# A change to a kernel

A Trainium2 kernel in Tile. Each change is traced through the code before it is run; then its result is given, and at the end why.

## The inputs

From the reference program:

~~~python
D_MODEL = 1024
BATCH = 1
SEQ = 1024
DEPTH = 1
PLE_DIM = 256
D_POOL = D_MODEL // 2
POOL_WINDOWS = (2, 4, 8, 16)
N_POOL_GROUPS = len(POOL_WINDOWS)
POOL_GROUP_DIM = D_POOL // N_POOL_GROUPS
SB_HEADS = 8
SB_HEAD_DIM = 64
D_SB = SB_HEADS * SB_HEAD_DIM
Q_BLOCK = 128
D_FF = ((8 * D_MODEL // 3 + 255) // 256) * 256
D_IN = D_POOL + 3 * D_SB + 2 * D_MODEL
RMS_EPS = 1e-6
kernel_name = "hybrid_pool_stickbreaking_gated_block"
_drawn_inputs = setup_inputs
def setup_inputs(seed: int = 0) -> dict:
    key = jax.random.key(seed)
    ks = jax.random.split(key, 20)
    f32 = jnp.float32
    def nrm(k, shape, fan_in):
        return jax.random.normal(k, shape, f32) * (fan_in ** -0.5)
    def gain(k, shape):
        return jnp.ones(shape, f32) + 0.02 * jax.random.normal(k, shape, f32)
    return {
        "x": jax.random.normal(ks[0], (BATCH, SEQ, D_MODEL), f32),
        "p": jax.random.normal(ks[1], (DEPTH, BATCH, SEQ, PLE_DIM), f32),
        "norm_mix": gain(ks[2], (DEPTH, D_MODEL)),
        "w_in": nrm(ks[3], (DEPTH, D_MODEL, D_IN), D_MODEL),
        "w_pool": nrm(ks[4], (DEPTH, N_POOL_GROUPS, POOL_GROUP_DIM, POOL_GROUP_DIM), POOL_GROUP_DIM),
        "pool_scale": gain(ks[5], (DEPTH, D_POOL)),
        "w_branch_a": nrm(ks[6], (DEPTH, D_POOL, D_MODEL), D_POOL),
        "w_branch_b": nrm(ks[7], (DEPTH, D_SB, D_MODEL), D_SB),
        "w_out": nrm(ks[8], (DEPTH, D_MODEL, D_MODEL), D_MODEL),
        "norm_ffn": gain(ks[9], (DEPTH, D_MODEL)),
        "w_ffn_gate": nrm(ks[10], (DEPTH, D_MODEL, D_FF), D_MODEL),
        "w_ffn_up": nrm(ks[11], (DEPTH, D_MODEL, D_FF), D_MODEL),
        "w_ffn_down": nrm(ks[12], (DEPTH, D_FF, D_MODEL), D_FF),
        "norm_ple": gain(ks[13], (DEPTH, D_MODEL)),
        "w_ple_gate": nrm(ks[14], (DEPTH, D_MODEL, D_MODEL), D_MODEL),
        "w_ple_proj": nrm(ks[15], (DEPTH, PLE_DIM, D_MODEL), PLE_DIM),
        "norm_final": gain(ks[16], (D_MODEL,)),
    }
def setup_inputs(seed=0):
    import zlib
    import numpy as np
    out = dict(_drawn_inputs(seed))
    spreads = {}
    factors = {'norm_mix': 4.624,
     'pool_scale': 6.54,
     'norm_ffn': 14.136,
     'norm_ple': 200.0,
     'norm_final': 23.438,
     'w_ple_gate': 23.144,
     'p': 8.0,
     'w_ple_proj': 8.0}
    for name, (base, spread) in spreads.items():
        noise = np.random.default_rng([zlib.crc32(name.encode()), seed]).standard_normal(out[name].shape)
        drawn = base * np.exp(spread * noise) if base else spread * noise
        out[name] = __import__('jax').numpy.asarray(drawn.astype(out[name].dtype))
    for name, factor in factors.items():
        out[name] = (out[name] * factor).astype(out[name].dtype)
    return out
~~~

## The kernel

This version passes the check below. Parts that the changes do not touch are left out, as marked.

~~~python
from contextlib import ExitStack
import concourse.bass as bass
import concourse.tile as tile
from concourse import mybir
from concourse.masks import make_identity
from concourse._compat import with_exitstack
F32 = mybir.dt.float32
F32R = mybir.dt.float32r
I32 = mybir.dt.int32
AF = mybir.ActivationFunctionType
ALU = mybir.AluOpType
PSUM = bass.MemoryType.PSUM
DRAM = bass.MemoryType.DRAM
P = 128
S = 1024
D = 1024
KT = D // P
DFF = 2816
FT = DFF // P
H = 8
HD = 64
EPS = 1e-6
HALF = 512
WINDOWS = (2, 4, 8, 16)
LAG = 1
AVLAG = 2
ATB = 7
NPT = 3
FILL_BIAS = 2
FILL_A = 0.8
FILL_END = 8
WARM = 8
EMB = (4, 3, 2, 2)
NEV = 8
NRAW = 6
DOWN = ("b11", "b21", "t2", "t1", "t3", "b22", "t4")
@with_exitstack
def hybrid_block(ctx, tc, xT, pT, gains, pscale, w_u, w_qk, w_v, w_ga, w_gb, w_pool, w_a, w_b,
                 w_out, w_gate, w_up, w_down, w_pg, w_pp, out):
    nc = tc.nc
    def pool(name, bufs=1, **kw):
        return tc.tile_pool(name=name, bufs=bufs, reuse_waits="tile", **kw)
    const = ctx.enter_context(pool("const"))
    dram = ctx.enter_context(tc.tile_pool(name="dram", bufs=1, space=DRAM))
    g_sb = const.tile([P, 4 * KT], F32, name="g_sb")
    nc.sync.dma_start(g_sb, gains)
    ones = const.tile([P, P], F32, name="ones")
    nc.vector.memset(ones, 1.0 / D)
    warm = const.tile([P, 1], F32, name="warm")
    nc.scalar.copy(warm, ones[:, :1])
    ident = const.tile([P, P], F32, name="ident")
    ps_sb = const.tile([P, 4], F32, name="ps_sb")
    rcnt = const.tile([P, 16], F32, name="rcnt")
    def gain(n, kt):
        return g_sb[:, n * KT + kt:n * KT + kt + 1]
    def hs(h):
        return slice(h * HALF, (h + 1) * HALF)
    def weight(src, cols):
        raw = wp.tile([P, D], F32, name="wraw")
        hi = wp.tile([P, D], F32R, name="whi")
        lo = wp.tile([P, D], F32R, name="wlo")
        nc.sync.dma_start(raw[:, :cols], src)
        for c in range(0, cols, HALF):
            cs = slice(c, c + HALF)
            split(hi[:, cs], lo[:, cs], raw[:, cs])
        return hi, lo
    def mm3(ps, w, x, first, last, onto=False):
        nc.tensor.matmul(ps, w[0], x[0], start=first, stop=False, skip_group_check=onto)
        nc.tensor.matmul(ps, w[0], x[1], start=False, stop=False, skip_group_check=onto)
        nc.tensor.matmul(ps, w[1], x[0], start=False, stop=last, skip_group_check=onto)
    def col(w, k):
        return w[0][:, k * P:(k + 1) * P], w[1][:, k * P:(k + 1) * P]
    def part(x, sl):
        return x[0][:, sl], x[1][:, sl]
    def steps(ps, w, x, sl, n=KT):
        for k in range(n):
            mm3(ps, col(w, k), part(x[k], sl), k == 0, k == n - 1)
            yield
    def project(ps, w, x, sl, n=KT):
        for _ in steps(ps, w, x, sl, n):
            pass
    def split(hi, lo, src, eng=None):
        nc.scalar.copy(hi, src)
        (eng or nc.vector).tensor_sub(lo, src, hi)
    def split_gain(hi, lo, src, g):
        nc.scalar.activation(hi, src, AF.Copy, scale=g)
        nc.vector.scalar_tensor_tensor(lo, src, g, hi, ALU.mult, ALU.subtract)
    def inv_rms(ps, acc, n, y):
        for t in range(n):
            nc.tensor.matmul(ps[:, t:t + 1], acc[:, t * P:(t + 1) * P], ones[:, :1], start=True, stop=True)
        a = const.tile([P, KT], F32, name="nrm_a", bufs=2)[:, :n]
        t = const.tile([P, KT], F32, name="nrm_t", bufs=2)[:, :n]
        nc.vector.tensor_scalar(a, ps[:, :n], EPS, None, ALU.add)
        nc.vector.tensor_scalar(y.bitcast(I32), a.bitcast(I32), -0.5, float(0x5f3759df), ALU.mult, ALU.add)
        for _ in range(3):
            nc.vector.tensor_mul(t, a, y)
            nc.vector.scalar_tensor_tensor(t, t, -0.5, y, ALU.mult, ALU.mult)
            nc.vector.scalar_tensor_tensor(y, t, 1.5, y, ALU.add, ALU.mult)
    def diagonal(diag, y, n):
        for t in range(n):
            nc.vector.tensor_scalar(diag[:, t * P:(t + 1) * P], ident, y[:, t:t + 1], float(D), ALU.mult, ALU.mult)
    def stat(psp, acc, n, diag):
        y = const.tile([P, KT], F32, name="nrm_y", bufs=2)[:, :n]
        inv_rms(psp.tile([P, HALF], F32, name="mm"), acc, n, y)
        diagonal(diag, y, n)
        return diag
    def spread(psp, diag, n):
        ps = psp.tile([P, HALF], F32, name="mm")[:, :n * P]
        nc.tensor.matmul(ps, ones, diag, start=True, stop=True)
        return ps
    def new_pair():
        return xhp.tile([P, S], F32R, name="xs"), xhp.tile([P, S], F32R, name="xs")
    def move(dst, src):
        nc.sync.dma_start(*(x.bitcast(F32) if x.dtype == F32R else x for x in (dst, src)))
    scr = lambda name, shape, dt=F32: dram.tile(shape, dt, name=name)
    d_q = [scr(f"d_q{i}", [2, P, S]) for i in range(4)]
# ... lines 117 to 120 left out
    d_g = [scr(f"d_g{i}", [P, S]) for i in range(KT)]
    d_e = [scr(f"d_e{i}", [P, S]) for i in range(KT)]
    d_o = {i: {n: scr(f"d_{n}{i}", [P, S]) for n in DOWN} for i in range(1, FT // 2 - 1)}
    d_l = [[scr(f"d_l{e}{h}", [P, S]) for h in range(2)] for e in range(2)]
    icol = const.tile([P, KT], F32, name="icol")
    ph1 = ctx.enter_context(ExitStack())
    p1c = ph1.enter_context(pool("p1c"))
    inv = p1c.tile([P, S], F32, name="inv")
# ... lines 129 to 136 left out
    u = [up.tile([P, S], F32, name=f"u{g}") for g in range(4)]
    xs = []
    wu = []
    with pool("start") as st:
        acc = st.tile([P, S], F32, name="acc")
        ps = ps8.tile([P, HALF], F32, name="mm")
        for _ in range(WARM):
            nc.tensor.matmul(ps[:, :P], ones, ones, start=True, stop=True)
        banks = [[ps8.tile([P, HALF], F32, name="mm") for _ in range(2)] for _ in range(3)]
        for k in range(KT):
            xt = st.tile([P, S], F32, name="xt", bufs=3)
            w = st.tile([P, HALF], F32, name="wraw", bufs=3)
            wh = st.tile([P, HALF], F32R, name=f"wuh{k}")
            wl = st.tile([P, HALF], F32R, name=f"wul{k}")
            pair = new_pair()
            if k == 0:
                nc.sync.dma_start(xt[:, hs(0)], xT[k][:, hs(0)])
                nc.sync.dma_start(w, w_u[k])
                nc.sync.dma_start(xt[:, hs(1)], xT[k][:, hs(1)])
                make_identity(nc, ident)
                split_gain(*part(pair, hs(0)), xt[:, hs(0)], gain(0, k))
                split(wh, wl, w)
                split_gain(*part(pair, hs(1)), xt[:, hs(1)], gain(0, k))
            else:
                nc.sync.dma_start(xt, xT[k])
                nc.sync.dma_start(w, w_u[k])
                split_gain(*pair, xt, gain(0, k))
                split(wh, wl, w)
            xs.append(pair)
            wu.append((wh, wl))
            for h in range(2):
                for m in range(3):
                    mm3(banks[m][h], col(wu[k], m), part(xs[k], hs(h)), k == 0, k == KT - 1)
            if k == 0:
                nc.scalar.activation(acc, xt, AF.Square)
            else:
                sq = st.tile([P, S], F32, name="sqx", bufs=2)
                nc.scalar.activation(sq, xt, AF.Square)
                nc.gpsimd.tensor_tensor(acc, acc, sq, ALU.add)
        nc.sync.dma_start(ps_sb, pscale)
        for c in range(1, 16):
            nc.gpsimd.memset(rcnt[:, 15 - c:16 - c], 1.0 / c)
        inv_rms(ps8.tile([P, HALF], F32, name="mm"), acc, KT, icol)
        dg = [st.tile([P, HALF], F32, name="diag", bufs=2) for _ in range(2)]
        for h in range(2):
            diagonal(dg[h], icol[:, 4 * h:4 * h + 4], 4)
        b3 = []
        for h in range(2):
            ps3 = ps8.tile([P, HALF], F32, name="mm")
            for k in range(KT):
                mm3(ps3, col(wu[k], 3), part(xs[k], hs(h)), k == 0, k == KT - 1)
                if k == 4:
                    nc.scalar.copy(inv[:, hs(h)], spread(ps8, dg[h], 4))
            b3.append(ps3)
            if h == 0:
                for m in range(3):
                    nc.vector.tensor_mul(u[m][:, hs(0)], banks[m][0], inv[:, hs(0)])
        for m in range(3):
            nc.vector.tensor_mul(u[m][:, hs(1)], banks[m][1], inv[:, hs(1)])
        for h in range(2):
            nc.vector.tensor_mul(u[3][:, hs(h)], b3[h], inv[:, hs(h)])
    def to_qk(pool, psp, i):
        dst = d_q[i] if i < 4 else d_k[i - 4]
        w = weight(w_qk[i], D)
        yield
        for h in range(2):
            ps = psp.tile([P, HALF], F32, name="mm")
            yield from steps(ps, w, xs, hs(h))
            f = tmp.tile([P, HALF], F32, name="ev")
            hi = pool.tile([P, HALF], F32R, name="evh")
            lo = pool.tile([P, HALF], F32R, name="evl")
            nc.vector.tensor_mul(f, ps, inv[:, hs(h)])
            split(hi, lo, f)
            move(dst[0, :, hs(h)], hi)
            move(dst[1, :, hs(h)], lo)
# ... lines 212 to 215 left out
    raw = abp.tile([P, 4 * P], F32, name="wpraw")
    wph = abp.tile([P, 4 * P], F32R, name="wph")
    wpl = abp.tile([P, 4 * P], F32R, name="wpl")
    nc.sync.dma_start(raw, w_pool)
    split(wph, wpl, raw)
    def pool_mix(g, w):
        cur, step = u[g], 1
        while step < w:
            nxt = abp.tile([P, S], F32, name="win", bufs=2)
# ... lines 225 to 227 left out
        po = abp.tile([P, S], F32, name="win", bufs=2)
        n = S - w + 1
        nc.vector.scalar_tensor_tensor(po[:, :n], cur[:, :n], 1.0 / w, u[g][:, :n], ALU.mult, ALU.subtract)
        nc.vector.tensor_mul(po[:, n:], cur[:, n:], rcnt[:, 16 - w:15])
        nc.vector.tensor_sub(po[:, n:], po[:, n:], u[g][:, n:])
        pl = (abp.tile([P, S], F32R, name="plh", bufs=2), abp.tile([P, S], F32R, name="pll", bufs=2))
        split(*pl, po)
        y = (yp.tile([P, S], F32R, name=f"yah{g}"), yp.tile([P, S], F32R, name=f"yal{g}"))
        for h in range(2):
            ps = ps8.tile([P, HALF], F32, name="mm")
            mm3(ps, col((wph, wpl), g), part(pl, hs(h)), True, True)
            split_gain(*part(y, hs(h)), ps, ps_sb[:, g:g + 1])
        ya.append(y)
    def run(x):
        for _ in x:
            pass
# ... lines 244 to 251 left out
    vb = [ps8.tile([P, HALF], F32, name="mm") for _ in range(KT)]
# ... lines 253 to 259 left out
    for tt in range(KT):
        vs = abp.tile([P, H, 2, HD], F32R, name="vs", bufs=2)
# ... lines 262 to 267 left out
    def gate(psp, w, h):
        ps = psp.tile([P, HALF], F32, name="mm")
        yield from steps(ps, w, xs, hs(h))
        f = tmp.tile([P, HALF], F32, name="ev")
        sg = tmp.tile([P, HALF], F32, name="sg")
        nc.vector.tensor_mul(f, ps, inv[:, hs(h)])
        nc.scalar.activation(sg, f, AF.Sigmoid)
        return sg
    def gate_a(psp, pool, m):
        w = weight(w_ga[m], D)
        yield
        for h in range(2):
            t = pool.tile([P, HALF], F32, name="ta", bufs=1)
            nc.sync.dma_start(t, d_t[m][:, hs(h)])
            sg = yield from gate(psp, w, h)
            nc.vector.tensor_mul(sg, sg, t)
            nc.sync.dma_start(d_m[m][:, hs(h)], sg)
    def gate_b(psp, m):
        w = weight(w_gb[m], D)
        yield
        for h in range(2):
            sg = yield from gate(psp, w, h)
            nc.sync.dma_start(d_g[m][:, hs(h)], sg)
# ... lines 291 to 293 left out
    def head_loads(h):
        pr, o = h // 2, (h % 2) * HD
        q = hlp.tile([P, S], F32R, name="hq")
        kh = hlp.tile([P, S], F32R, name="hkh")
        kl = hlp.tile([P, S], F32R, name="hkl")
        v = hlp.tile([P, KT, P], F32R, name="hv")
# ... lines 300 to 307 left out
    for m in range(KT):
# ... lines 309 to 311 left out
        for h in range(2):
            ps = ps8.tile([P, HALF], F32, name="mm")
            project(ps, w, ya, hs(h), 4)
            t = tmp.tile([P, HALF], F32, name=("ev", "sg")[h])
# ... lines 316 to 321 left out
    yb = [ybp.tile([P, S], F32, name=f"yb{i}") for i in range(4)]
    with att, pool("att", 2) as ap, ExitStack() as pss:
# ... lines 324 to 327 left out
        def scores(ld, qt):
# ... lines 329 to 331 left out
            z = psz.tile([P, S], F32, name="z")
# ... lines 333 to 341 left out
            b = ap.tile([P, S], F32, name="beta", bufs=LAG + 1)
            r = ap.tile([P, S], F32, name="fail")
# ... lines 344 to 351 left out
        def new_ats(nb):
            ats = [(ap.tile([P, 2, 2 * P], F32R, name="ath", bufs=ATB),
                    ap.tile([P, 2, 2 * P], F32R, name="atl", bufs=ATB)) for _ in range(nb // 2)]
            for x in ats[0]:
                nc.gpsimd.memset(x[:, 0, P:].bitcast(F32), 0.0)
            return ats
        def turn(b, qt, ats):
            e = qt % 2
            for c in range(0, KT - qt, 4):
                nblk = min(4, KT - qt - c)
                pt = pst.tile([P, 4, P], F32, name="pt")
# ... lines 363 to 372 left out
        def values(ld, j, ats, av):
            v = ld[3]
            nb = KT - 2 * j
            for bi in range(nb):
                ah, al = ats[bi // 2]
                nc.tensor.matmul(av, v[:, 2 * j + bi, :], ah[:, bi % 2, :], start=bi == 0, stop=False)
                nc.tensor.matmul(av, v[:, 2 * j + bi, :], al[:, bi % 2, :], start=False, stop=bi == nb - 1)
        def att_out(h, hh, av):
            o = (h % 2) * HD
            own, oth = slice(o, o + HD), slice(HD - o, 2 * HD - o)
            y = ap.tile([P, HALF], F32, name="yo")
            nc.scalar.copy(y[own, :], av[oth, :])
            nc.vector.tensor_add(yb[h // 2][own, hs(hh)], av[own, :], y[own, :])
        def fillers():
            for i in (2, 6, 3, 7):
                yield from to_qk(ap, psm, i)
            for m in range(KT):
                yield from gate_a(psm, ap, m)
            for m in range(KT):
                yield from gate_b(psm, m)
        fill = fillers()
        state = {"owed": 0.0, "left": 4 * 17 + 16 * 17}
        next(fill)
        def spend(x):
            state["owed"] += x
            while state["owed"] >= 1 and state["left"] > FILL_END:
                state["owed"] -= 1
                state["left"] -= 1
                next(fill, None)
        slots = [(h, qt) for h in range(H) for qt in range(KT)]
        made, avs, ats = {}, {}, {}
        rate = (state["left"] - FILL_END) / sum(KT - qt + FILL_BIAS for _, qt in slots)
        def do_turn(i):
            h, qt = slots[i]
            if qt % 2 == 0:
                ats[h, qt // 2] = new_ats(KT - qt)
            turn(made.pop(i), qt, ats[h, qt // 2])
        def do_values(i):
            h, qt = slots[i]
            if qt % 2 == 0:
                return
            j = qt // 2
            if j % 2 == 0:
                avs[h] = pso.tile([P, HALF], F32, name="av")
            values(loads[h], j, ats.pop((h, j)), avs[h][:, (j % 2) * 2 * P:(j % 2 + 1) * 2 * P])
            if j % 2 == 1:
                att_out(h, j // 2, avs[h])
        with tc.manual_schedule(engines={nc.tensor.engine}):
# ... lines 421 to 438 left out
    psp = ctx.enter_context(pool("psp", 8, space=PSUM))
    def bank():
        return psp.tile([P, HALF], F32, name="mm")
    ybsp = ph1.enter_context(pool("ybsp"))
    ybs = []
    for i, t in enumerate(yb):
        pair = ybsp.tile([P, S], F32R, name=f"ybh{i}"), ybsp.tile([P, S], F32R, name=f"ybl{i}")
# ... lines 446 to 449 left out
    def piece(src):
        raw = fp.tile([P, HALF], F32, name="wraw", bufs=NRAW)
        nc.sync.dma_start(raw, src)
        return raw
    def halves(raw):
        n = raw.shape[-1]
        pair = (fp.tile([P, HALF], F32R, name="whi", bufs=4)[:, :n], fp.tile([P, HALF], F32R, name="wlo", bufs=4)[:, :n])
        split(*pair, raw)
        return pair
    def pieces(src):
        return [halves(piece(src[:, hs(c)])) for c in range(2)]
    def whole(ps, w, x, sl):
        for k in range(KT):
            mm3(ps, col(w[k // 4], k % 4), part(x[k], sl), k == 0, k == KT - 1)
    def ev(n=HALF):
        return fp.tile([P, HALF], F32, name="ev", bufs=NEV)[:, :n]
    def pair_tile(pool):
        return pool.tile([P, S], F32R, name="t")
    def sides(t):
        return t[:, :HALF], t[:, HALF:]
    def operand(pool, n=4):
        return [sides(pair_tile(pool)) for _ in range(n)]
# ... lines 472 to 475 left out
    mg = [(mgp.tile([P, S], F32R, name=f"mgh{m}"), mgp.tile([P, S], F32R, name=f"mgl{m}")) for m in range(KT)]
    rp = ph1.enter_context(pool("rld", 3))
    for m in range(KT):
        w = weight(w_b[m], 4 * P)
        for h in range(2):
            sg = rp.tile([P, HALF], F32, name="rg")
            ma = rp.tile([P, HALF], F32, name="rm")
# ... lines 483 to 491 left out
    x2a = x2p.tile([P, KT, S], F32, name="x2")
    x2 = [x2a[:, m, :] for m in range(KT)]
# ... lines 494 to 497 left out
    acc = opp.tile([P, S], F32, name="acc")
    def square_into(acc, m, sl, eng):
        if m == 0:
            nc.scalar.activation(acc[:, sl], x2[m][:, sl], AF.Square)
        else:
            sq = ev(sl.stop - sl.start)
            nc.scalar.activation(sq, x2[m][:, sl], AF.Square)
            eng.tensor_add(acc[:, sl], acc[:, sl], sq)
    b11, b21 = operand(tap), operand(tap)
    inv_ps = []
    def normed(k, h):
        t = ev()
        nc.vector.scalar_tensor_tensor(t, x2[k][:, hs(h)], gain(1, k), inv_ps[h], ALU.mult, ALU.mult)
        return t
# ... lines 512 to 514 left out
        ps = bank()
# ... lines 516 to 522 left out
        ps = bank()
# ... lines 524 to 537 left out
    def embeds():
        for c in range(4):
            w = halves(piece(w_pp[c]))
            for e in range(2):
                for h in range(2):
                    ps = bank()
                    for k in range(2):
                        mm3(ps, col(w, 2 * e + k), pts[k][h], k == 0, k == 1)
                    o = ev()
                    nc.scalar.copy(o, ps)
                    nc.sync.dma_start(d_e[2 * c + e][:, hs(h)], o)
                    yield
    emb = embeds()
    def embed(n):
        for _ in range(n):
            next(emb, None)
    embed(EMB[0])
    dg = stat(psp, acc[:, hs(1)], 4, ev())
# ... lines 556 to 562 left out
    t3, t4 = operand(tb2), operand(tb2)
    def product(a, b, cols=range(4), ps=None):
        first = ps is None
        ps = bank() if first else ps
        for k, x in enumerate(b):
            mm3(ps, col(a, cols[k]), x, first and k == 0, k == len(b) - 1, not first)
        return ps
    def strassen(src, out):
        a11, a12, a21, a22 = (piece(src[e][:, hs(c)]) for e in range(2) for c in range(2))
        def kept(ps):
            t = ev()
            nc.scalar.copy(t, ps)
            return t
# ... lines 576 to 580 left out
        s1 = fp.tile([P, HALF], F32, name="ws")
# ... lines 582 to 585 left out
        product(halves(a11), t2, ps=x)
# ... lines 587 to 591 left out
        product(halves(a21), t3, ps=x)
        out(1, 1, x, p5)
        yield
        product(halves(a12), b22, ps=y)
        out(0, 1, y, u2)
        yield
        product(halves(a22), t4, ps=x)
# ... lines 599 to 601 left out
    def gate_out(e, h, ps, t):
        if t is None:
            t = ev()
            nc.scalar.activation(t, ps, AF.Silu)
        else:
            nc.vector.tensor_add(t, ps, t)
            nc.scalar.activation(t, t, AF.Silu)
        gated[e, h] = t
    writes = []
    def flush(n):
        for _ in range(min(n, len(writes))):
            move(*writes.pop(0))
    def up_out(ys):
        def f(e, h, ps, t):
            g = gated.pop((e, h))
            if t is None:
                nc.vector.tensor_mul(g, ps, g)
                t = g
            else:
                nc.vector.tensor_add(t, ps, t)
                nc.vector.tensor_mul(t, t, g)
            ys[e, h] = t
        return f
    def to_dram(dst, src):
        t = pair_tile(spare)
        split(*sides(t), src)
        writes.append((dst, t))
    def stage(ys, store):
# ... lines 630 to 638 left out
        nc.gpsimd.tensor_sub(ys[0, 1], ys[1, 1], ys[0, 1])
        yield
        store("t2", ys[0, 0])
        nc.gpsimd.tensor_sub(ys[1, 0], ys[1, 0], ys[0, 0])
        yield
        store("t3", ys[0, 1])
        yield
        store("t4", ys[1, 0])
        yield
    def run(x):
        for _ in x:
            pass
    embed(EMB[1])
    inv_ps.append(spread(psp, dg, 4))
    first = strassen([w_gate[0], w_gate[1]], gate_out)
    for i in range(4):
        if i == EMB[2]:
            next(first)
            next(first)
        y12, y11, y22 = normed(i, 1), normed(i, 0), normed(i + 4, 1)
        nc.vector.tensor_sub(y11, y12, y11)
        split(*t1[i], y11)
        split(*b22[i], y22)
        nc.gpsimd.tensor_sub(y11, y22, y11)
        split(*t2[i], y11)
        nc.gpsimd.tensor_sub(y12, y22, y12)
        split(*t3[i], y12)
        y21 = normed(i + 4, 0)
        nc.gpsimd.tensor_sub(y21, y21, y11)
        split(*t4[i], y21, nc.gpsimd)
        embed(EMB[3])
    embed(16)
    NF = FT // 2
    NC = FT // 4
    homes = {0: [tbp] * 6 + [spare] * 4 + [tap] * 4, 1: [tap] * 4 + [tbp] * 10,
             2: [tbp] * 2 + [spare] * 4 + [tap] * 8, 3: [tbp] * 12 + [spare] * 2, 4: [tap] * 7}
    def loading(c, o):
        home = iter(homes[c])
        for n in DOWN:
            o.setdefault(n, [])
            for i in (2 * c + 1, 2 * c + 2):
                if i < NF - 1:
                    t = pair_tile(next(home))
                    move(t, d_o[i][n])
                    o[n].append(sides(t))
                    yield
    def plain_store(ys):
        for (e, h), y in ys.items():
            to_dram(d_l[e][h], y)
            yield
    plain = [[], []]
    def plain_loading():
        for e in range(2):
            for h in range(2):
                t = pair_tile(tap)
                move(t, d_l[e][h])
                plain[e].append(sides(t))
                yield
    staging = iter(())
    op = {}
    ops = loading(0, op)
    for i in range(NF):
        g = strassen([w_gate[2 * i], w_gate[2 * i + 1]], gate_out) if i else first
        for _ in g:
            next(staging, None)
            flush(1)
        run(staging)
        flush(len(writes))
        ys = {}
        early = plain_loading()
        for n, _ in enumerate(strassen([w_up[2 * i], w_up[2 * i + 1]], up_out(ys))):
            if i == NF - 1 and n > 0:
                for _ in range(2):
                    next(early if n < 3 else ops)
        if i == 0:
            staging = plain_store(ys)
        elif i < NF - 1:
            staging = stage(ys, lambda n, y, d=d_o[i]: to_dram(d[n], y))
    tb2x.close()
    tb3x = ctx.enter_context(ExitStack())
    tb3 = tb3x.enter_context(pool("tb3"))
    wsp = tb3x.enter_context(pool("wsp", 2))
    last = {}
    def keep(n, y):
        t = tb3.tile([P, S], F32R, name=f"k{n}")
        split(*sides(t), y)
        last[n] = sides(t)
    staging = stage(ys, keep)
    units = [(c, mpp) for c in range(NC) for mpp in range(KT // 4)]
    q = HALF // 2
    class Weights:
        def __init__(self, c, mp):
            self.c, self.mp = c, mp
            self.w = [None] * 7
        def load(self, e):
            at = (4 * self.c + 2) * P
            t = piece(w_down[2 * self.mp + e][:, at:at + HALF])
            v = [t.rearrange("p (k e d) -> p e k d", e=2, d=P)[:, e] for e in range(2)]
            if e == 0:
                self.x, (self.a11, self.a12) = t, v
            else:
                self.y, (self.a21, self.a22) = t, v
        def sums(self):
            self.sx, self.s1 = ev(), ev(q)
            s2, s4 = (self.sx.rearrange("p (k e d) -> p e k d", e=2, d=P)[:, e] for e in range(2))
            s1 = self.s1.rearrange("p (k d) -> p k d", d=P)
            nc.gpsimd.tensor_add(s1, self.a21, self.a22)
            nc.gpsimd.tensor_sub(s2, s1, self.a11)
            nc.gpsimd.tensor_sub(self.a21, self.a11, self.a21)
            nc.gpsimd.tensor_sub(s4, self.a12, s2)
        def both(self, n, m, w):
            self.w[n], self.w[m] = (w, (0, 2)), (w, (1, 3))
        def w1(self):
            self.both(0, 1, halves(self.x))
        def w2(self):
            self.both(2, 5, halves(self.sx))
        def ws(self):
            pair = tuple(wsp.tile([P, q], F32R, name=n) for n in ("wsh", "wsl"))
            split(*pair, self.s1)
            self.w[3] = pair, (0, 1)
        def w3(self):
            self.both(4, 6, halves(self.y))
    def target(mp, n):
        e, h = ((0, 0), (0, 0), (0, 1), (1, 1), (1, 1), (0, 1), (1, 0))[n]
        return 2 * mp + e, h
    pair = [Weights(0, 0), Weights(0, 1)]
    for w in pair:
        for e in range(2):
            w.load(e)
    for m2 in range(KT // 2):
        raw = fp.tile([P, HALF], F32, name="wraw", bufs=NRAW)
        nc.sync.dma_start(raw.rearrange("p (m n) -> p m n", m=2),
                          w_down[2 * m2:2 * m2 + 2, :, :2 * P].rearrange("m p n -> p m n"))
        w = halves(raw)
        if m2 > 1:
            pair[m2 - 2].sums()
        for e in range(2):
            for h in range(2):
                ps = bank()
                for k in range(2):
                    mm3(ps, col(w, 2 * e + k), plain[k][h], k == 0, k == 1)
                xx = x2[2 * m2 + e][:, hs(h)]
                nc.vector.tensor_add(xx, ps, xx)
            next(staging, None)
            if m2 > 0:
                next(ops, None)
    run(staging)
    run(ops)
    for w in pair:
        w.w1()
    pair[0].w2()
    xs3 = []
    fresh = []
    def final(m, h):
        split_gain(*part(xs3[m], hs(h)), x2[m][:, hs(h)], gain(2, m))
    with tc.manual_schedule(engines={e.engine for e in (nc.tensor, nc.vector, nc.scalar, nc.gpsimd, nc.sync)}):
        waiting = None
        def evacuate():
            m, h, ps, done = waiting
            xx = x2[m][:, hs(h)]
            nc.vector.tensor_add(xx, ps, xx)
            if done:
                fresh.append((m, h))
        for u, (c, mpp) in enumerate(units):
            if mpp == 0:
                nxt = {}
                ops = loading(c + 1, nxt) if c < NC - 1 else iter(())
                if c == NC - 1:
                    tbx.close()
                    sparex.close()
                    xsp = ctx.enter_context(pool("xsp", side="right"))
                    xs3 += [(xsp.tile([P, S], F32R, name=f"xsh{m}"), xsp.tile([P, S], F32R, name=f"xsl{m}"))
                            for m in range(KT)]
            ahead = [Weights(units[u + 1][0], 2 * units[u + 1][1] + i) for i in range(2)] if u + 1 < len(units) else None
            steps = {0: [pair[1].w2], 1: [pair[0].ws], 2: [pair[1].ws], 3: [pair[0].w3], 4: [pair[1].w3]}
            if ahead:
                a, b = ahead
                loads = {0: [(a, 0), (a, 1)], 1: [(b, 0)], 6: [(b, 1)]}
                steps |= {7: [a.sums], 9: [b.sums], 11: [a.w1], 12: [b.w1], 13: [a.w2]}
            else:
                loads = {}
            banks = [{}, {}]
            for slot in range(14):
                n, i = divmod(slot, 2)
                for w, e in loads.get(slot, ()):
                    w.load(e)
                w, cols = pair[i].w[n]
                name = "xzxyxyx"[n]
                x = op[DOWN[n]] + ([last[DOWN[n]]] if c == NC - 1 else [])
                ps = banks[i][name] = product(w, x, cols, banks[i].get(name))
                if waiting:
                    evacuate()
                waiting = *target(2 * mpp + i, n), ps, c == NC - 1 and n not in (0, 2, 3)
                for step in steps.get(slot, ()):
                    step()
                if c == NC - 1 and fresh:
                    final(*fresh.pop(0))
                if mpp == 0 and slot % 2 == 1 and slot < 12 or mpp == 1 and slot % 2 == 1 or mpp == 1 and slot in (4, 8):
                    next(ops, None)
            if c < NC - 1 and mpp == 1:
                run(ops)
                op = nxt
            pair = ahead
        evacuate()
        for x in fresh:
            final(*x)
    tb3x.close()
    tapx.close()
    pp = ctx.enter_context(pool("ple"))
    acc = pp.tile([P, S], F32, name="acc")
    inv3 = pp.tile([P, S], F32, name="inv3")
    inv4 = pp.tile([P, S], F32, name="inv4")
    def ple_gate(m, w, sl):
        pe = pp.tile([P, HALF], F32, name="pe", bufs=3)[:, :sl.stop - sl.start]
        nc.sync.dma_start(pe, d_e[m][:, sl])
        pg = bank()[:, :sl.stop - sl.start]
        whole(pg, w, xs3, sl)
        return pg, pe
    def finish(m, pg, pe, sl):
        n = sl.stop - sl.start
        a = ev(n)
        nc.vector.tensor_mul(a, pg, inv3[:, sl])
        nc.scalar.activation(a, a, AF.Sigmoid)
        nc.vector.tensor_mul(a, pe, a)
        nc.vector.tensor_add(x2[m][:, sl], x2[m][:, sl], a)
        square_into(acc, m, sl, nc.vector)
    def output(sl):
        n = sl.stop - sl.start
        for c in range(0, KT, 2):
            o = pp.tile([P, 2 * HALF], F32, name="o", bufs=3)[:, :2 * n].rearrange("p (m n) -> p m n", m=2)
            for m in range(c, c + 2):
                nc.vector.scalar_tensor_tensor(o[:, m - c, :], x2[m][:, sl], gain(3, m), inv4[:, sl],
                                               ALU.mult, ALU.mult)
            nc.sync.dma_start(out[c:c + 2, :, sl].rearrange("m p n -> p m n"), o)
    def squares(h):
        for m in range(KT):
            square_into(acc, m, hs(h), nc.vector)
    def spread_into(inv, sl, dg):
        nc.scalar.copy(inv[:, sl], spread(psp, dg, (sl.stop - sl.start) // P))
    held = []
    for m in range(KT):
        w = pieces(w_pg[m])
        held.append((m, *ple_gate(m, w, hs(1))))
        if m == 0:
            squares(1)
        elif m == 1:
            dg = stat(psp, acc[:, hs(1)], 4, ev())
            squares(0)
        elif m == 2:
            spread_into(inv3, hs(1), dg)
            dg = stat(psp, acc[:, hs(0)], 4, ev())
        elif m == 3:
            spread_into(inv3, hs(0), dg)
        while m > 1 and held:
            finish(*held.pop(0), hs(1))
    def scale(m, sl):
        nc.scalar.activation(x2[m][:, sl], x2[m][:, sl], AF.Copy, scale=gain(3, m))
    def times(c, n, sl, eng, inv):
        for m in range(c, c + n):
            eng.tensor_mul(x2[m][:, sl], x2[m][:, sl], inv)
        nc.sync.dma_start(out[c:c + n, :, sl].rearrange("m p n -> p m n"), x2a[:, c:c + n, sl])
    ws = []
    for m in range(KT):
        w = pieces(w_pg[m])
        if m < KT - 2:
            finish(m, *ple_gate(m, w, hs(0)), hs(0))
            scale(m, hs(0))
        else:
            ws.append((m, w))
        if m == 0:
            dg = stat(psp, acc[:, hs(1)], 4, ev())
        if m == 1:
            spread_into(inv4, hs(1), dg)
            output(hs(1))
    q2, q3 = slice(0, 2 * P), slice(2 * P, HALF)
    for m, w in ws:
        finish(m, *ple_gate(m, w, q2), q2)
    (m, w), (m1, w1) = ws
    finish(m, *ple_gate(m, w, q3), q3)
    dg = stat(psp, acc[:, q2], 2, ev(2 * P))
    finish(m1, *ple_gate(m1, w1, q3), q3)
    nc.scalar.copy(inv4[:, q2], spread(psp, dg, 2))
    dg = stat(psp, acc[:, q3], 2, ev(2 * P))
    for m, _ in ws:
        scale(m, q2)
    for c in (0, 4):
        times(c, 4, q2, nc.gpsimd, inv4[:, q2])
    for m, _ in ws:
        scale(m, q3)
    ps = spread(psp, dg, 2)
    nc.scalar.copy(inv4[:, q3], ps)
    times(0, 2, q3, nc.gpsimd, inv4[:, q3])
    times(2, 3, q3, nc.vector, ps)
    times(5, 3, q3, nc.vector, ps)
def _cols(w):
    k, m = w.shape
    return w.reshape(k // P, P, m // P, P).transpose(2, 1, 0, 3).reshape(m // P, P, k)
def kernel(**inputs):
    import numpy as np
    import concourse.bacc as bacc
    from concourse.bass_utils import run_bass_kernel_spmd
    a = {k: np.asarray(v) for k, v in inputs.items()}
    w_in = a["w_in"][0]
    vec = lambda v: v.reshape(-1, P).T
    arrays = {
        "xT": a["x"][0, ::-1].T.reshape(KT, P, S),
        "pT": a["p"][0, 0, ::-1].T.reshape(2, P, S),
        "gains": np.concatenate([vec(a[n].reshape(-1)) for n in ("norm_mix", "norm_ffn", "norm_ple", "norm_final")], 1),
        "pscale": vec(a["pool_scale"][0]),
        "w_u": w_in[:, :512].reshape(KT, P, 512),
        "w_qk": _cols(w_in[:, 512:1536]),
        "w_v": w_in[:, 1536:2048].reshape(4, 2, P, 512).transpose(0, 2, 1, 3).reshape(4, P, D),
        "w_ga": _cols(w_in[:, 2048:3072]),
        "w_gb": _cols(w_in[:, 3072:]),
        "w_pool": a["w_pool"][0].transpose(1, 0, 2).reshape(P, 4 * P),
        "w_a": _cols(a["w_branch_a"][0]),
        "w_b": _cols(a["w_branch_b"][0]),
        "w_out": _cols(a["w_out"][0]),
        "w_gate": _cols(a["w_ffn_gate"][0]),
        "w_up": _cols(a["w_ffn_up"][0]),
        "w_down": _cols(a["w_ffn_down"][0]),
        "w_pg": _cols(a["w_ple_gate"][0]),
        "w_pp": _cols(a["w_ple_proj"][0]).reshape(4, 2, P, 2 * P).transpose(0, 2, 1, 3).reshape(4, P, 4 * P),
    }
    arrays = {f"in_{n}": np.ascontiguousarray(v) for n, v in arrays.items()}
    nc = bacc.Bacc("TRN2", target_bir_lowering=False, num_devices=1)
    args = [nc.dram_tensor(n, v.shape, mybir.dt.from_np(v.dtype), kind="ExternalInput").ap() for n, v in arrays.items()]
    args.append(nc.dram_tensor("out_0", (KT, P, S), F32, kind="ExternalOutput").ap())
    with tile.TileContext(nc) as tc:
        hybrid_block(tc, *args)
    r = run_bass_kernel_spmd(nc, [arrays], core_ids=[0])
    got = r.results[0]["out_0"]
    return np.ascontiguousarray(got.reshape(D, S).T[::-1]).reshape(1, S, D)
~~~

## The check

Each version is built for the chip and then run in the instruction-level simulator with its race detector on. The run must end, and the outputs must be finite and agree with the reference within bounds. A version can fail by a data race, a semaphore race, a deadlock, NaN or inf, wrong values, a read of memory that it has not written, or a refusal by the build. The simulator fills memory that was never written with NaN and refuses most reads of bytes that still belong to an earlier tile. Tile gives a tile its slot at its first write; tiles of one tag take their slots in the order in which the code first writes them, while other ready work may be reordered; a deadlock over slots is found when the kernel is built.

## Change 1, to the kernel above

~~~diff
--- before.py
+++ after.py
@@ -36,7 +36,7 @@
 DOWN = ("b11", "b21", "t2", "t1", "t3", "b22", "t4")
 @with_exitstack
 def hybrid_block(ctx, tc, xT, pT, gains, pscale, w_u, w_qk, w_v, w_ga, w_gb, w_pool, w_a, w_b,
-                 w_out, w_gate, w_up, w_down, w_pg, w_pp, out):
+                 w_out, w_gate, w_up, w_down, w_pg, w_pp, out, outT):
     nc = tc.nc
     def pool(name, bufs=1, **kw):
         return tc.tile_pool(name=name, bufs=bufs, reuse_waits="tile", **kw)
@@ -86,8 +86,11 @@
         nc.scalar.activation(hi, src, AF.Copy, scale=g)
         nc.vector.scalar_tensor_tensor(lo, src, g, hi, ALU.mult, ALU.subtract)
     def inv_rms(ps, acc, n, y):
+        accs = acc if isinstance(acc, list) else [acc]
         for t in range(n):
-            nc.tensor.matmul(ps[:, t:t + 1], acc[:, t * P:(t + 1) * P], ones[:, :1], start=True, stop=True)
+            for i, a in enumerate(accs):
+                nc.tensor.matmul(ps[:, t:t + 1], a[:, t * P:(t + 1) * P], ones[:, :1],
+                                 start=i == 0, stop=i == len(accs) - 1)
         a = const.tile([P, KT], F32, name="nrm_a", bufs=2)[:, :n]
         t = const.tile([P, KT], F32, name="nrm_t", bufs=2)[:, :n]
         nc.vector.tensor_scalar(a, ps[:, :n], EPS, None, ALU.add)
@@ -791,7 +794,8 @@
     fresh = []
     def final(m, h):
         split_gain(*part(xs3[m], hs(h)), x2[m][:, hs(h)], gain(2, m))
-    with tc.manual_schedule(engines={e.engine for e in (nc.tensor, nc.vector, nc.scalar, nc.gpsimd, nc.sync)}):
+    every = {e.engine for e in (nc.tensor, nc.vector, nc.scalar, nc.gpsimd, nc.sync)}
+    with tc.manual_schedule(engines=every):
         waiting = None
         def evacuate():
             m, h, ps, done = waiting
@@ -847,89 +851,187 @@
     pp = ctx.enter_context(pool("ple"))
     acc = pp.tile([P, S], F32, name="acc")
     inv3 = pp.tile([P, S], F32, name="inv3")
-    inv4 = pp.tile([P, S], F32, name="inv4")
-    def ple_gate(m, w, sl):
-        pe = pp.tile([P, HALF], F32, name="pe", bufs=3)[:, :sl.stop - sl.start]
-        nc.sync.dma_start(pe, d_e[m][:, sl])
-        pg = bank()[:, :sl.stop - sl.start]
-        whole(pg, w, xs3, sl)
-        return pg, pe
-    def finish(m, pg, pe, sl):
+    inv4 = pp.tile([P, HALF], F32, name="inv4")
+    wkp = ctx.enter_context(pool("wkp"))
+    KEEP = KT // 2
+    q2, q3 = slice(0, 2 * P), slice(2 * P, HALF)
+    kept, raws, pes = {}, {}, {}
+    def load(j):
+        m = j % KT
+        if j < KT or m < KEEP:
+            raws[j] = [piece(w_pg[m][:, hs(c)]) for c in range(2)]
+    def load_pe(j):
+        pes[j] = pp.tile([P, HALF], F32, name="pe", bufs=4)
+        nc.sync.dma_start(pes[j], d_e[j % KT][:, hs(1 if j < KT else 0)])
+    w = {}
+    def prep(j, c):
+        m = j % KT
+        if j not in w:
+            w[j] = kept.get(m, [])
+        if len(w[j]) == 2:
+            return
+        raw = raws[j][c]
+        if m < KEEP:
+            pair = halves(raw)
+        else:
+            pair = [wkp.tile([P, HALF], F32R, name=f"{n}{m}{c}") for n in ("kh", "kl")]
+            split(*pair, raw)
+            kept.setdefault(m, w[j])
+        w[j].append(pair)
+    def gate_steps(ps, j, sl):
+        for k in range(KT):
+            mm3(ps, col(w[j][k // 4], k % 4), part(xs3[k], sl), k == 0, k == KT - 1)
+            yield k
+    def finish(m, ps, pe, sl, sq=None):
         n = sl.stop - sl.start
         a = ev(n)
-        nc.vector.tensor_mul(a, pg, inv3[:, sl])
+        nc.vector.tensor_mul(a, ps, inv3[:, sl])
         nc.scalar.activation(a, a, AF.Sigmoid)
+        yield
         nc.vector.tensor_mul(a, pe, a)
         nc.vector.tensor_add(x2[m][:, sl], x2[m][:, sl], a)
-        square_into(acc, m, sl, nc.vector)
-    def output(sl):
-        n = sl.stop - sl.start
-        for c in range(0, KT, 2):
-            o = pp.tile([P, 2 * HALF], F32, name="o", bufs=3)[:, :2 * n].rearrange("p (m n) -> p m n", m=2)
-            for m in range(c, c + 2):
-                nc.vector.scalar_tensor_tensor(o[:, m - c, :], x2[m][:, sl], gain(3, m), inv4[:, sl],
-                                               ALU.mult, ALU.mult)
-            nc.sync.dma_start(out[c:c + 2, :, sl].rearrange("m p n -> p m n"), o)
-    def squares(h):
-        for m in range(KT):
-            square_into(acc, m, hs(h), nc.vector)
-    def spread_into(inv, sl, dg):
-        nc.scalar.copy(inv[:, sl], spread(psp, dg, (sl.stop - sl.start) // P))
-    held = []
-    for m in range(KT):
-        w = pieces(w_pg[m])
-        held.append((m, *ple_gate(m, w, hs(1))))
-        if m == 0:
-            squares(1)
-        elif m == 1:
-            dg = stat(psp, acc[:, hs(1)], 4, ev())
-            squares(0)
-        elif m == 2:
-            spread_into(inv3, hs(1), dg)
-            dg = stat(psp, acc[:, hs(0)], 4, ev())
-        elif m == 3:
-            spread_into(inv3, hs(0), dg)
-        while m > 1 and held:
-            finish(*held.pop(0), hs(1))
-    def scale(m, sl):
-        nc.scalar.activation(x2[m][:, sl], x2[m][:, sl], AF.Copy, scale=gain(3, m))
-    def times(c, n, sl, eng, inv):
-        for m in range(c, c + n):
-            eng.tensor_mul(x2[m][:, sl], x2[m][:, sl], inv)
-        nc.sync.dma_start(out[c:c + n, :, sl].rearrange("m p n -> p m n"), x2a[:, c:c + n, sl])
-    ws = []
-    for m in range(KT):
-        w = pieces(w_pg[m])
-        if m < KT - 2:
-            finish(m, *ple_gate(m, w, hs(0)), hs(0))
-            scale(m, hs(0))
+        if sq is None:
+            sq = acc[:, sl] if m == 0 else ev(n)
+        nc.scalar.activation(sq, x2[m][:, sl], AF.Square)
+        if sl.start < HALF:
+            nc.scalar.activation(x2[m][:, sl], x2[m][:, sl], AF.Copy, scale=gain(3, m))
+        yield
+        if 0 < m and not (m == KT - 1 and sl.start < HALF):
+            nc.vector.tensor_add(acc[:, sl], acc[:, sl], sq)
+        yield
+    def do(*steps):
+        for x in steps:
+            next(x, None)
+    def squares(h, ms):
+        for m in ms:
+            if m == 0:
+                nc.scalar.activation(acc[:, hs(h)], x2[m][:, hs(h)], AF.Square)
+            else:
+                sq = ev()
+                nc.scalar.activation(sq, x2[m][:, hs(h)], AF.Square)
+                nc.vector.tensor_add(acc[:, hs(h)], acc[:, hs(h)], sq)
+    def spread_into(inv, dg):
+        nc.scalar.copy(inv, spread(psp, dg, 4))
+    def tokens(ps_of, sl, ms):
+        for t in range(sl.start // P, sl.stop // P):
+            for m in ms:
+                if (t, m // 4) not in ps_of:
+                    ps_of[t, m // 4] = bank()
+                nc.tensor.transpose(ps_of[t, m // 4][:, m % 4 * P:(m % 4 + 1) * P],
+                                    x2[m][:, t * P:(t + 1) * P], ident)
+    def tokens_out(ps_of, y, t, c, eng):
+        o = ev()
+        i = t % 2
+        if eng is nc.scalar:
+            nc.scalar.activation(o, ps_of[t, c], AF.Copy, scale=y[:, i:i + 1])
         else:
-            ws.append((m, w))
-        if m == 0:
-            dg = stat(psp, acc[:, hs(1)], 4, ev())
-        if m == 1:
-            spread_into(inv4, hs(1), dg)
-            output(hs(1))
-    q2, q3 = slice(0, 2 * P), slice(2 * P, HALF)
-    for m, w in ws:
-        finish(m, *ple_gate(m, w, q2), q2)
-    (m, w), (m1, w1) = ws
-    finish(m, *ple_gate(m, w, q3), q3)
-    dg = stat(psp, acc[:, q2], 2, ev(2 * P))
-    finish(m1, *ple_gate(m1, w1, q3), q3)
-    nc.scalar.copy(inv4[:, q2], spread(psp, dg, 2))
-    dg = stat(psp, acc[:, q3], 2, ev(2 * P))
-    for m, _ in ws:
-        scale(m, q2)
-    for c in (0, 4):
-        times(c, 4, q2, nc.gpsimd, inv4[:, q2])
-    for m, _ in ws:
-        scale(m, q3)
-    ps = spread(psp, dg, 2)
-    nc.scalar.copy(inv4[:, q3], ps)
-    times(0, 2, q3, nc.gpsimd, inv4[:, q3])
-    times(2, 3, q3, nc.vector, ps)
-    times(5, 3, q3, nc.vector, ps)
+            nc.vector.tensor_scalar(o, ps_of[t, c], y[:, i:i + 1], None, ALU.mult)
+        nc.sync.dma_start(outT[t][:, hs(c)], o)
+    with tc.manual_schedule(engines=every):
+        load(0)
+        load(1)
+        for c in range(2):
+            prep(0, c)
+        load(2)
+        waits = []
+        rows = {}
+        def products(j, sl, hooks={}):
+            ps = bank()[:, :sl.stop - sl.start]
+            for k in gate_steps(ps, j, sl):
+                if k in hooks:
+                    hooks[k]()
+            return ps
+        state = {}
+        def stat_at(name, accs, n):
+            def f():
+                y = const.tile([P, KT], F32, name="nrm_y", bufs=2)[:, :n]
+                inv_rms(bank(), accs, n, y)
+                state[name] = y
+                if n == 4:
+                    dg = state[name, "dg"] = ev()
+                    diagonal(dg, y, 4)
+            return f
+        def spread_at(name, inv):
+            return lambda: spread_into(inv, state[name, "dg"])
+        def output(ms):
+            for c in ms:
+                o = pp.tile([P, 2, HALF], F32, name="o", bufs=2)
+                for m in range(c, c + 2):
+                    nc.vector.scalar_tensor_tensor(o[:, m - c, :], x2[m][:, hs(1)], gain(3, m), inv4, ALU.mult, ALU.mult)
+                nc.sync.dma_start(out[c:c + 2].rearrange("m p n -> p m n"), o)
+        hooks = {1: {4: stat_at(31, acc[:, hs(1)], 4)}, 2: {1: spread_at(31, inv3[:, hs(1)])},
+                 6: {4: stat_at(30, acc[:, hs(0)], 4)}, 7: {1: spread_at(30, inv3[:, hs(0)])},
+                 9: {3: stat_at(41, acc[:, hs(1)], 4)}, 10: {1: spread_at(41, inv4)}}
+        for j in range(14):
+            m, sl = j % KT, hs(1 if j < KT else 0)
+            if j == 1:
+                squares(1, range(1, KT))
+            load_pe(j)
+            ps = products(j, sl, hooks.get(j, {}))
+            if j == 0:
+                squares(1, [0])
+            todo = []
+            if j > 2:
+                todo = [waits.pop(0) for _ in range(min(len(waits), 2))]
+            f = [finish(*t) for t in todo]
+            waits.append((m, ps, pes[j], sl))
+            do(*f)
+            prep(j + 1, 0)
+            do(*f)
+            prep(j + 1, 1)
+            do(*f)
+            if 2 < j < 6:
+                squares(0, range(*((0, 3), (3, 6), (6, KT))[j - 3]))
+            if j + 3 < 2 * KT:
+                load(j + 3)
+            if j > 10 and j < 14:
+                output(((0,), (2,), (4, 6))[j - 11])
+        ps6, ps7 = {}, {}
+        sq = {}
+        def quarter(j, q, hooks={}):
+            return products(j, q, hooks)
+        def begin(m, ps, q):
+            if m == KT - 1:
+                sq[q.start] = ev(2 * P)
+            return finish(m, ps, pes[KT + m][:, q], q, sq.get(q.start) if m == KT - 1 else None)
+        load_pe(14)
+        load_pe(15)
+        f5 = [finish(*t) for t in waits]
+        prep(15, 0)
+        a2 = quarter(14, q2)
+        do(*f5)
+        do(*f5)
+        do(*f5)
+        b2 = quarter(15, q2)
+        f = begin(6, a2, q2)
+        do(f)
+        do(f)
+        do(f)
+        a3 = quarter(14, q3)
+        f = begin(7, b2, q2)
+        do(f)
+        do(f)
+        do(f)
+        b3 = quarter(15, q3, {2: stat_at(42, [acc[:, q2], sq[0]], 2)})
+        f = begin(6, a3, q3)
+        do(f)
+        do(f)
+        do(f)
+        o2, o3 = {}, {}
+        tokens(o2, q2, range(KT))
+        f = begin(7, b3, q3)
+        do(f)
+        tokens_out(o2, state[42], 0, 0, nc.scalar)
+        do(f)
+        tokens(o3, q3, range(KT - 1))
+        tokens_out(o2, state[42], 0, 1, nc.vector)
+        stat_at(43, [acc[:, q3], sq[2 * P]], 2)()
+        tokens(o3, q3, [KT - 1])
+        for c in range(2):
+            tokens_out(o2, state[42], 1, c, nc.scalar)
+        for t in (2, 3):
+            for c in range(2):
+                tokens_out(o3, state[43], t, c, (nc.vector, nc.scalar)[c])
 def _cols(w):
     k, m = w.shape
     return w.reshape(k // P, P, m // P, P).transpose(2, 1, 0, 3).reshape(m // P, P, k)
@@ -963,9 +1065,11 @@
     arrays = {f"in_{n}": np.ascontiguousarray(v) for n, v in arrays.items()}
     nc = bacc.Bacc("TRN2", target_bir_lowering=False, num_devices=1)
     args = [nc.dram_tensor(n, v.shape, mybir.dt.from_np(v.dtype), kind="ExternalInput").ap() for n, v in arrays.items()]
-    args.append(nc.dram_tensor("out_0", (KT, P, S), F32, kind="ExternalOutput").ap())
+    args.append(nc.dram_tensor("out_0", (KT, P, HALF), F32, kind="ExternalOutput").ap())
+    args.append(nc.dram_tensor("out_1", (HALF // P, P, D), F32, kind="ExternalOutput").ap())
     with tile.TileContext(nc) as tc:
         hybrid_block(tc, *args)
     r = run_bass_kernel_spmd(nc, [arrays], core_ids=[0])
-    got = r.results[0]["out_0"]
-    return np.ascontiguousarray(got.reshape(D, S).T[::-1]).reshape(1, S, D)
+    late, early = (np.asarray(r.results[0][n]) for n in ("out_1", "out_0"))
+    got = np.concatenate([late.reshape(HALF, D), early.reshape(D, HALF).T])
+    return np.ascontiguousarray(got[::-1]).reshape(1, S, D)
~~~

### Trace

1. The hunks, in order.
 - The signature gains `outT`.
 - `inv_rms` accepts a list of accumulators, summed in PSUM by start/stop flags.
 - `every` names the engine set.
 - The tail is rewritten under a second `manual_schedule(engines=every)`. `inv4` shrinks to HALF columns. Pool `wkp` holds kept weights. `pe` goes to 4 buffers and `o` to 2. `finish` becomes a generator, and tokens 0..511 leave through PE transposes.
 - The host gets two outputs and joins them.

2. Space. The new `ple` pool holds acc 4, inv3 4, inv4 2, pe 8 and o 8, which is 26 KiB. `wkp` holds 4 m × 2 c × 2 tiles of 2 KiB, which is 32 KiB, so 58 KiB in all. Just before, `tb3x` closes (seven `k` tiles of 4 KiB plus `wsp` 4 KiB, 32 KiB) and `tapx` closes (`homes[2]` takes 8 `tap` tiles, 32 KiB). The 58 KiB goes where 64 KiB were live. The exact placement depends on left-out pool lines, but no shortage is shown.

3. Weights. `load(0)`, `load(1)` and `load(2)` take all six `wraw` slots, with `prep(0)` between. At the end of trip j, `load(j+3)` follows `prep(j+1)`, so only raws j+2 and j+3 are live: four. Does `prep` ever index a missing `raws`? For j = 12, m = 4, `w[12] = kept.get(4)` has two entries and returns. For j = 4, `kept.setdefault(m, w[j])` stores the list and the append follows, so the c = 1 call finds length 1 and adds the second. j = 8..11 are reloaded because `m < KEEP`. `whi` and `wlo` have four slots: w[j] and w[j+1], and the slots reused belong to w[j-1], whose matmuls precede. No missing raw, no cycle.

4. `waits` and `pe`. After j = 2 the list is [0,1,2]. j = 3 pops 0 and 1, then holds [2,3]; j = 4 pops both, leaving [4]; from then on trip j pops j-1. `load_pe(4)` needs slot 0, freed by finish(0) in trip 3. At the last trips `load_pe(14)` and `load_pe(15)` need pe 10 and 11, finished in trips 11 and 12. The sync queue runs in order, and each of its waits points to earlier traced work.

5. Statistics of the FFN result. acc[:, hs(1)] gets m = 0 in trip 0 and m = 1..7 at the start of trip 1; stat 31 runs inside trip 1 at k = 4, and the spread into inv3[:, hs(1)] in trip 2. The first finish, in trip 3, reads it. acc[:, hs(0)] gets 0-2, 3-5 and 6-7 in trips 3, 4 and 5; stat 30 is in trip 6 and the spread in trip 7; finish of j = 8 in trip 9 reads it. Is x2 altered before its square? finish touches hs(1) only from trip 3 and hs(0) only from trip 9. Both squares precede.

6. Final statistics for hs(1). finish(0) rewrites acc[:, hs(1)] in trip 3, after stat 31. finish(7) runs all three steps in trip 8, so its add is in before stat 41 at j = 9, k = 3. inv4 is written in trip 10, and `output` runs in trips 11 to 13 for pairs 0, 2, then 4 and 6. x2 there is unscaled because of `if sl.start < HALF`, and `output` applies gain(3, m) once.

7. Final statistics for hs(0). acc starts at finish of j = 8. m = 5 ends with three `do(*f5)`. m = 6 adds each quarter in its third `do`. m = 7 skips the add, and its square goes to `sq[0]` or `sq[256]`. `stat_at(42, [acc[:, q2], sq[0]], 2)` runs in b3 after all three steps of begin(7, b2, q2). Stat 43 follows the second `do(f)` of begin(7, b3, q3), the step that writes `sq[2 * P]`. The missing third `do` would only reach a skipped add. The key 2 * P equals q3.start.

8. PSUM flags in `inv_rms`. For column t the first matmul has start, the second does not, and column t+1 starts only afterwards. By the Trainium skill's PSUM page, `first_mm` clears the bits of a whole bank but not data. Column t is already complete then, so its value survives. Gate steps interleaved around it write another `bank()`.

9. Transposes. Each writes a fp32 128-column strip of a 512-column bank; `ident` is fp32 and reads x2 in fp32. In o3 strips 4..6 of a bank are written, then 7 later; bits cleared by the later one leave the data. Is x2 scaled by then? In finish step 2 Square comes before the Copy with gain on the same engine, both before the transposes. For m = 7, q3, `tokens(o3, q3, [KT - 1])` follows step 2.

10. Banks in the tail. tokens(o2) takes 4 with b3 live. `do(f)` then reads b3 and `tokens_out` 0,0 frees one, so tokens(o3) brings live banks to 3 + 4 = 7. `tokens_out` 0,1 frees another before stat 43's bank. At most 8 are held, and the engine reading a bank is never asked to wait on later PE work. Each bank being its own tile, no two engines share one unordered.

11. `ev`, eight slots. In the squares each is freed by the following DVE add, already traced. `dg` is held from trip 9 to 10 with one finish's `a` beside it. In the tail at most `sq[0]` or `sq[256]`, a finish's `a` and square, and a few `o` tiles are live. `sq` is created before `a` yet written later; the slot is taken at first write, so no order is broken. `nrm_y` has two buffers: y43 takes the one of y41, last read by `diagonal`, while y42 stays for `tokens_out`.

12. Values and operands. `inv_rms` puts token p of block t on partition p, column t, with ones = 1/D, so y[:, t % 2] is the per-partition factor for a transposed block. The [P, 1] scales are legal for ScalarE and VectorE reading PSUM into SBUF; no GpSimd instruction touches PSUM in the tail. Rebound names (`state`, `w`, `kept`) are used by earlier closures only in finished work; `strassen` has its own `kept`.

13. Host. out_1 reshapes to tokens 0..511 by D; out_0, as (D, 512), transposes to tokens 512..1023. They are joined and then reversed, matching the old `.T[::-1]`. `args` order is out_0, out_1, as in the signature.

14. Weighing. No fault was found. The riskiest access is stat 43 reading `sq[2 * P]` from a half-run generator, closed by the second `do(f)` before it. Remaining doubt is pool placement and slot order in lines not shown. A pass is the forecast.

Verdict before the run: it passes the check (chance of passing: 86 in 100).

### Result

The version passed the check. It also gave the right result on a Trainium2 chip.

## Why change 1 passed

A near version deadlocked:

~~~text
DeadlockException: Deadlock detected!
Tile pe_12371 (needed by I-12372, InstDMACopy from kernel.py::864) is waiting for a slot of tag 'pe' (without tag= or offset=, a tile's tag is its name) of pool 'ple' (bufs=3); all of that tag's slots are held by pe_12311, pe_12317, pe_12331.
If the tiles on a line above must be live at the same time, raise bufs= for their tag or give some of them another tag.
  line 1066, in kernel: with tile.TileContext(nc) as tc:
~~~

From that version to this one:

~~~diff
--- before.py
+++ after.py
@@ -861,6 +861,7 @@
         if j < KT or m < KEEP:
             raws[j] = [piece(w_pg[m][:, hs(c)]) for c in range(2)]
-        pe = pes[j] = pp.tile([P, HALF], F32, name="pe", bufs=3)
-        nc.sync.dma_start(pe, d_e[m][:, hs(1 if j < KT else 0)])
+    def load_pe(j):
+        pes[j] = pp.tile([P, HALF], F32, name="pe", bufs=4)
+        nc.sync.dma_start(pes[j], d_e[j % KT][:, hs(1 if j < KT else 0)])
     w = {}
     def prep(j, c):
@@ -920,5 +921,5 @@
                                     x2[m][:, t * P:(t + 1) * P], ident)
     def tokens_out(ps_of, y, t, c, eng):
-        o = pp.tile([P, HALF], F32, name="ot", bufs=4)
+        o = ev()
         i = t % 2
         if eng is nc.scalar:
@@ -966,4 +967,5 @@
             if j == 1:
                 squares(1, range(1, KT))
+            load_pe(j)
             ps = products(j, sl, hooks.get(j, {}))
             if j == 0:
@@ -993,4 +995,6 @@
                 sq[q.start] = ev(2 * P)
             return finish(m, ps, pes[KT + m][:, q], q, sq.get(q.start) if m == KT - 1 else None)
+        load_pe(14)
+        load_pe(15)
         f5 = [finish(*t) for t in waits]
         prep(15, 0)
~~~

The easiest place to break was the `pe` slots under `manual_schedule(engines=every)`. The first tile finishes only in trip 3, because `if j > 2:` guards the pop.

The passing code runs `load_pe(j)` at the head of trip j. By trip 3, tiles 0 to 3 hold the four slots of `bufs=4`. `load_pe(4)` in trip 4 takes the slot that finish(0) released in trip 3.

The near version wrote `pe` inside `load(j)` with `bufs=3`. Three loads precede the loop, and the loop's first `load(j + 3)` needs a fourth tile. The message shows this: pe_12371 waits while pe_12311, pe_12317 and pe_12331 hold all slots of `bufs=3`.

Those tiles are likely 0 to 2, and pe_12371 likely tile 3. The likely cycle: the write of tile 3 blocks the sync queue, so the weights of `load(4)` stay behind it. The read `nc.vector.tensor_mul(a, pe, a)` of finish(0) is traced after `prep(4, 0)`, which needs those weights.

The slot rule comes from the message; the order comes from the code. Moving the load late keeps weight prefetch off the `pe` slots. Whether the move alone, with three slots, would pass is not run.

The trace in hindsight. The forecast was right. Step 4 decided it: it followed `waits`, placed finish(0) in trip 3 and found that the slots of tiles 10 and 11 are free before `load_pe(14)` and `load_pe(15)`. It did not say that four tiles are live in trip 3, nor why a `pe` load three trips early would be fatal with three slots. Step 14 instead ranked the read of `sq[2 * P]` as riskiest.

Step 2 rested partly on left-out pool lines for the placement of its 58 KiB. The pass settles that doubt, and the slot order left open in step 14, for this build. The separate chip run gave the right result.

To carry over. When loads are prefetched under a manual schedule, count the live tiles of each tag up to the first trip that releases one. Check whether a load waiting for a slot stands, on its in-order queue, ahead of data that the release needs.
